# A change to a kernel

A Trainium2 kernel in Tile. Each change is traced through the code before it is run; then its result is given, and at the end why.

## The inputs

From the reference program:

~~~python
D_MODEL = 1024
BATCH = 1
SEQ = 512
DEPTH = 2
N_MIXERS = 2
EXPAND = 2
D_INNER = EXPAND * D_MODEL
HEAD_SIZE = 64
N_HEADS = D_INNER // HEAD_SIZE
LORA_DECAY = 64
LORA_A = 64
LORA_V = 32
N_LERP = 6
CONV_WIDTH = 3
N_RWKV = (DEPTH + 1) // 2
N_CONV = DEPTH // 2
RMS_EPS = 1e-6
GN_EPS = 64e-5
L2_EPS = 1e-12
DEPTH_2 = 1
CHUNK = 64
CONV_DIM = D_MODEL // 2
CONV_WIDTH_2 = 31
N_HEADS_2 = 8
HEAD_DIM = 64
ATT_DIM = N_HEADS_2 * HEAD_DIM
QBLOCK = 128
D_FF = ((8 * D_MODEL + 3 * 256 - 1) // (3 * 256)) * 256
EPS = 1e-6
IN_COLS = 2 * CONV_DIM + 3 * ATT_DIM + 2 * D_MODEL
_drawn_inputs = setup_inputs
def setup_inputs(seed=0):
    out = dict(first_inputs(seed))
    for name, value in second_inputs(seed + 1).items():
        if name != "x":
            out[name + "_2"] = value
    return out
def setup_inputs(seed=0):
    import zlib
    import numpy as np
    out = dict(_drawn_inputs(seed))
    spreads = {}
    factors = {'a_w1': 3.381,
     'a_w2': 3.38,
     'a_lnw': 3.843,
     'a_lnb': 3.817,
     'conv_ln_b_2': 5.103,
     'b_conv_branch_2': 2.964,
     'b_norm': 3.903}
    for name, (base, spread) in spreads.items():
        noise = np.random.default_rng([zlib.crc32(name.encode()), seed]).standard_normal(out[name].shape)
        drawn = base * np.exp(spread * noise) if base else spread * noise
        out[name] = __import__('jax').numpy.asarray(drawn.astype(out[name].dtype))
    for name, factor in factors.items():
        out[name] = (out[name] * factor).astype(out[name].dtype)
    return out
~~~

## The kernel

This version passes the check below. Parts that the changes do not touch are left out, as marked.

~~~python
from contextlib import ExitStack
from functools import partial
import concourse.bass as bass
import concourse.tile as tile
from concourse import mybir
from concourse._compat import with_exitstack
F32 = mybir.dt.float32
F32R = mybir.dt.float32r
I32 = mybir.dt.int32
AF = mybir.ActivationFunctionType
ALU = mybir.AluOpType
AX = mybir.AxisListType
PSUM = bass.MemoryType.PSUM
DRAM = bass.MemoryType.DRAM
P = 128
T = 512
NT = T // P
D = 1024
KD = D // P
DI = 2048
KI = DI // P
C = 64
NC = T // C
# ... lines 24 to 30 left out
class Products:
    def __init__(self, nc, wraw, whl, wx, psum, engines, count=0, run=1):
        self.nc, self.wraw, self.whl, self.wx, self.psum, self.engines = nc, wraw, whl, wx, psum, engines
# ... lines 34 to 36 left out
    def fetch(self, src, nk, nf, twice=False, pool=None):
        nc = self.nc
        i = self.count = self.count + 1
        raw = self.wx.tile([P, 1024], F32, tag="wr", name="wr", bufs=1) if i % 3 == 2 else \
            self.wraw.tile([P, 1024], F32, tag="wr", name="wr")
        src = src.rearrange("(k p) f -> p k f", p=P)
# ... lines 43 to 49 left out
    def high(self, raw, nk, n, pool):
        hi = pool.tile([P, 1024], F32R, tag="wh", name="wh")
        copy = self.nc.scalar.copy(out=hi[:, :n], in_=raw[:, :n])
# ... lines 53 to 56 left out
        lo = pool.tile([P, 1024], F32R, tag="wl", name="wl")
        for eng, sl in zip(self.engines, (slice(0, n // 2), slice(n // 2, n))):
            eng.tensor_tensor(out=lo[:, sl], in0=raw[:, sl], in1=hi[:, sl].bitcast(F32), op=ALU.subtract)
        return tuple(z[:, :n].rearrange("p (k f) -> p k f", k=nk) for z in (hi, lo))
    def load_chunk(self, src, nk, nf, twice=False, pool=None):
        f = self.fetch(src, nk, nf, twice, pool)
        return self.low(self.high(*f), *f)
    def dense_feat(self, ps, src, x, nk):
        nc = self.nc
        xh, xl = x
        wh, wl = self.load_chunk(src, nk, P)
# ... lines 68 to 72 left out
    def feat_group(self, ws, x, late=()):
        nc = self.nc
        xh, xl = x
        late = list(late)
        pss = [self.bank() for _ in ws]
        for half in range(2):
            sl = slice(half * 256, half * 256 + 256)
# ... lines 80 to 87 left out
    def dense_tok(self, pss, src, x, nk, done, tail=1, ahead=(), prep=None):
# ... lines 89 to 92 left out
        def mm(w, c, k, t):
            wh, wl = w
# ... lines 95 to 118 left out
    def out_proj(self, src, x, nk, first, finish, ahead=(), tail=3, prep=None):
# ... lines 120 to 125 left out
def two_block_kernel(ctx, tc, A, out):
# ... lines 127 to 133 left out
    wraw = ctx.enter_context(tc.tile_pool(name="wraw", bufs=2))
    whl = ctx.enter_context(tc.tile_pool(name="whl", bufs=2))
    small = ctx.enter_context(tc.tile_pool(name="small", bufs=2))
    dram = ctx.enter_context(tc.tile_pool(name="dram", bufs=1, space=DRAM))
# ... lines 138 to 140 left out
    def slot(i, dt=F32R, name=None):
        return rc.tile([P, KD, T], dt, tag=f"s{i}", name=name or f"s{i}")
    def split(hi, lo, src):
        copy = nc.scalar.copy(out=hi, in_=src)
# ... lines 145 to 181 left out
    def pack(name, items, pool, psum, prev=None):
        raw = pool.tile([P, P], F32, tag="pk", name=name + "_raw", bufs=4)
# ... lines 184 to 188 left out
        for key in items:
# ... lines 190 to 197 left out
        for key, o in offs.items():
# ... lines 199 to 209 left out
    kbD, zrD, nD = ([dram.tile([P, w], F32, tag=f"{n}{j}", name=f"{n}{j}") for j in range(KI)]
                    for n, w in (("kbD", 1024), ("zrD", 1024), ("nD", T)))
    with ExitStack() as rk_ctx:
# ... lines 213 to 232 left out
        kz = rk_ctx.enter_context(tc.tile_pool(name="kz", bufs=1))
        for name, shape in (("sums", [P, KI // 2, 2, NC, 2]), ("pcl", [P, KI // 2, 2, NC])):
            sconst[name] = kz.tile(shape, F32, tag=name, name=name)
        iv = rk_ctx.enter_context(tc.tile_pool(name="iv", bufs=1))
        shared = dict(xg=[], VU=[], y2=[])
# ... lines 238 to 241 left out
def pre_phase(nc, tc, A, E):
    pack, col, cols, slot, power, hid = (E[k] for k in ("pack", "col", "cols", "slot", "power", "hid"))
    wraw, whl, small, ident, ones, x_v = (E[k] for k in ("wraw", "whl", "small", "ident", "ones", "x_v"))
# ... lines 245 to 251 left out
    with ExitStack() as s:
        hp = s.enter_context(tc.tile_pool(name="hp", bufs=1))
        wx = s.enter_context(tc.tile_pool(name="wx0", bufs=2))
# ... lines 255 to 263 left out
        def lerp(out, idx, k, sl=slice(0, T)):
# ... lines 265 to 399 left out
        class Hidden:
# ... lines 401 to 404 left out
            def step(self, k):
                wh, wl = self.w
# ... lines 407 to 461 left out
        for i, (key, m, a) in enumerate((("a_w0", 0.5, None), ("a_a0", 0.5, None), ("a_ka", 0.5, None),
                                         ("a_ka", -0.5, 1.0))):
# ... lines 464 to 467 left out
        for b in range(0, P, 32):
            src = ident[b:b + 32, b:b + 32].rearrange("p (c u g) -> p c u g", u=1, g=4)
            nc.gpsimd.tensor_copy(out=turned[b:b + 32].rearrange("p c (u g) -> p c u g", g=4),
                                  in_=src.to_broadcast([32, 8, 8, 4]))
        nc.vector.transpose(out=xone, in_=turned)
        ahead["w"] = M.load_chunk(A["a_w_in"][0, 1][:, 0:P], KD, P, pool=whl)
# ... lines 474 to 478 left out
HEADS = (slice(0, 64), slice(64, 128))
# ... lines 480 to 483 left out
class Ops(list):
    def op(self, eng, cost, fn, pri, key, deps=(), use=(), new=(), dma=0.0, mode=None):
        self.append(dict(eng=eng, cost=cost, fn=fn, pri=pri, key=key, deps=deps, use=use, new=new, dma=dma, mode=mode,
                         j=key[0]))
def emit_ops(nc, tc, ops, bufs):
    ET = mybir.EngineType
    order = list_schedule(ops, bufs)
    with tc.manual_schedule(engines={ET.PE, ET.DVE, ET.Activation, ET.Pool, ET.SP}):
        for o in order:
            o["fn"]()
INVERSE = dict(Nq=2, dn=1, X32=1, xtmp=1, Xd=1, X64=2, XT=1, FT=1)
def inverse(nc, E, L, q, pm, deps=()):
    iv, nD, shared = E["iv"], E["nD"], E["shared"]
    rmask, xone = (E["sconst"][k] for k in ("rmask", "xone"))
    S = shared[q] = {}
    op, pri = L.op, 20 if q == 0 else q - 0.5
    def K(*a):
        return (q,) + a
    if "FT" not in shared:
        shared["FT"] = iv.tile([P, 17, 32], F32, tag="FT", name="FT")
        nc.gpsimd.memset(shared["FT"], 0.0)
    FT = shared["FT"]
    def ld_n():
# ... lines 507 to 513 stand in the diff
            nc.scalar.copy(out=N[:, :, 0:32], in_=N[:, :, 32:64])
        return go
    def dn(p):
        def go():
            if p == 0:
                S["dn"] = iv.tile([P, 2, 32, 32], F32, tag="dn", name="dn")
            src = S["N"][:, p].rearrange("p hd cp c -> p c (hd cp)")[:, 0:32, :]
            nc.vector.transpose(out=S["dn"][:, p].rearrange("p i (u g) -> p i u g", g=4),
                                in_=src.rearrange("p c (u o) -> p c u o", o=1).to_broadcast([P, 32, 8, 4]))
        return go
    def x32():
        S["X32"] = iv.tile([P, 2, 8, 32], F32, tag="X32", name="X32")
        nc.scalar.copy(out=S["X32"].rearrange("p j c r -> p j (c r)"),
# ... lines 527 to 530 left out
    def x_mul(i):
        def go():
            if i == 31:
                S["xtmp"] = iv.tile([P, 2, 80], F32, tag="xtmp", name="xtmp")
            w, c = 8 - i // 4, i // 4
            nc.vector.tensor_tensor(out=tmp(i),
                                    in0=S["dn"][:, :, i:i + 1, 0:i].to_broadcast([P, 2, w, i]),
                                    in1=S["X32"][:, :, c:, i:i + 1].to_broadcast([P, 2, w, i]), op=ALU.mult)
        return go
    def x_sub(i):
        def go():
            X = S["X32"][:, :, i // 4:, 0:i]
            nc.vector.tensor_tensor(out=X, in0=X, in1=tmp(i), op=ALU.subtract)
        return go
    for h in range(2):
        op("ACT", 0.6, n_diag(h), pri + 0.1, K("n_diag", h), [K("ld_n")], ["Nq"])
    for p in range(2):
        op("DVE", 1.15, dn(p), pri + 0.1, K("dn", p), [K("n_diag", 0), K("n_diag", 1)],
           ["Nq"] + (["dn"] if p else []), [] if p else ["dn"])
    op("ACT", 0.6, x32, pri, K("x32"), [], [], ["X32"])
    prev = [K("dn", 0), K("dn", 1), K("x32")]
    for i in range(31, 0, -1):
        cst = 0.08 + 2 * i * (8 - i // 4) / 960
        op("DVE", cst, x_mul(i), pri + 0.1, K("x_mul", i), prev,
# ... lines 555 to 558 left out
        def go():
            if p == 0:
                S["Xd"] = iv.tile([P, 2, 8, 32], F32, tag="Xd", name="Xd")
            nc.vector.transpose(out=S["Xd"][:, p].rearrange("p u (c g) -> p c u g", g=4),
                                in_=S["X32"][:, p].rearrange("p c (u g) -> p c u g", g=4))
        return go
    def place(b):
        def go():
            if b == 0:
                S["X64"] = iv.tile([P, 16, C], F32, tag="X64", name="X64", bufs=2)
                S["X"] = S["X64"].rearrange("p (j hd cp) c -> p j hd cp c", j=2, hd=2)
            nc.scalar.activation(out=S["X64"][:, :, 32 * b:32 * b + 32],
                                 in_=S["Xd"].rearrange("p j u c -> p (j u) c"), func=AF.Copy,
                                 scale=rmask[:, b:b + 1])
# ... lines 573 to 583 left out
    def ft_mm():
        N = S["N"].rearrange("p j hd cp c -> p (j hd cp) c")
# ... lines 586 to 591 left out
    def h_out(h):
        def go():
            r = slice(64 * h, 64 * h + 32)
            nc.scalar.activation(out=S["X64"][r, :, 32:64], in_=S["ps_h"][r], func=AF.Copy, scale=-1.0)
        return go
    for p in range(2):
        op("DVE", 0.43, xd(p), pri + 0.1, K("xd", p), prev, ["X32"] + (["Xd"] if p else []), [] if p else ["Xd"])
    for b in range(2):
        op("ACT", 0.6, place(b), pri + 0.1, K("place", b), [K("xd", 0), K("xd", 1)],
           ["Xd"] + (["X64"] if b else []), [] if b else ["X64"])
    op("DVE", 0.69, xt, pri + 0.1, K("xt"), [K("place", 0)], ["X64"], ["XT"])
    op("PE", 0.9, ft_mm, pri + 0.1, K("ft_mm"), [K("xt")], ["Nq", "XT"], ["m"], mode="q")
    op("ACT", 0.6, ft, pri + 0.1, K("ft"), [K("ft_mm")], [("m", "ft_mm")], ["FT"])
    op("PE", 0.9, h_mm, pri + 0.1, K("h_mm"), [K("ft"), K("place", 1)], ["FT", "X64"], ["m"], mode="q")
    for h in range(2):
        op("ACT", 0.6, h_out(h), pri + 0.1, K("h_out", h), [K("h_mm")], [("m", "h_mm"), "X64"])
# ... lines 608 to 614 left out
def gate_input(nc, L, E, key, deps, pri):
    rc, xgD, xg = E["rc"], E["xgD"], E["shared"]["xg"]
    def ld_xg(k):
        def go():
            if k == 0:
                xg.append(rc.tile([P, KD, T], F32R, tag="s2", name="xg_hi"))
                xg.append(rc.tile([P, KD, T], F32R, tag="s3", name="xg_lo"))
            nc.sync.dma_start(out=xg[1][:, k, :].bitcast(F32), in_=xgD[:, k, :])
        return go
    def xg_hi(k):
        def go():
            nc.scalar.copy(out=xg[0][:, k, :], in_=xg[1][:, k, :].bitcast(F32))
        return go
    def xg_lo(k):
        def go():
            nc.vector.tensor_tensor(out=xg[1][:, k, :], in0=xg[1][:, k, :].bitcast(F32),
                                    in1=xg[0][:, k, :].bitcast(F32), op=ALU.subtract)
        return go
    for k in range(KD):
# ... lines 634 to 644 stand in the diff
        def go():
            E["shared"]["VU"].append(iv.tile([P, NC, 2, C], F32, tag=f"VU{p}", name=f"VU{p}"))
            clear_own(nc, E["shared"]["VU"][p], p)
        return go
    def ld_v(p):
        def go():
            v_rows(nc, E["vD"], E["shared"]["VU"][p], p)
        return go
# ... lines 653 to 662 stand in the diff
    gmask = E["sconst"]["gmask"]
    reset, hind, rkind, half, sums, pcl = (E["sconst"][k] for k in ("reset", "hind", "rkind", "half", "sums", "pcl"))
    l2 = E["low_rank"]
    L = Ops()
    op = L.op
    with ExitStack() as s:
        sc = s.enter_context(tc.tile_pool(name="sc1", bufs=1))
        pl = s.enter_context(tc.tile_pool(name="pl", bufs=2, space=PSUM))
        pk = s.enter_context(tc.tile_pool(name="pk", bufs=2, space=PSUM))
        pn = s.enter_context(tc.tile_pool(name="pn", bufs=1, space=PSUM))
        pm = s.enter_context(tc.tile_pool(name="pm1", bufs=1, space=PSUM))
        bufs1 = dict(sg=2, dec=2, inv=1, tha=1, kmod=2, kap=1, ksq=1, kap_p=1, rkp=1, rt=2, N=2)
        def st(shape, name):
            return sc.tile(shape, F32, tag=name, name=name, bufs=bufs1[name])
        def chunks(t):
            return t.rearrange("p (c s) -> p c s", s=C)
        def build(j):
            S = {}
            f0, q, p = j * P, j // 2, j % 2
            mine, other = (slice(0, 4, 3), slice(1, 3)) if p == 0 else (slice(1, 3), slice(0, 4, 3))
            if j == 0:
                S.update(E["ahead"])
            def K(*a):
                return (j,) + a
# ... lines 687 to 690 left out
            for eng, cost, step, pri, key, deps, use, new in (
                    ("SP", 0.3, "load", j - 1.4, K("ld_l2"), [], [], ["l2r"]),
                    ("ACT", 0.31, "high", j - 0.5, K("l2h"), [K("ld_l2")], ["l2r"], ["l2h"]),
                    ("DVE", 0.33, "low", j - 0.5, K("l2l"), [K("l2h")], ["l2r", "l2h"], ["l2l"])):
                op(eng, cost if j else 0.0, partial(l2[step], S, j) if j else (lambda: None), pri, key, deps, use, new,
                   dma=0.7 if j else 0.0)
            def lora(i, x):
                def go():
                    ps = pl.tile([P, T], F32, tag="l", name=f"ps_l{i}")
                    nc.tensor.matmul(ps, S["lh"][:, i, :], x, start=True, stop=False)
                    nc.tensor.matmul(ps, l2lo[:, i, :], x, start=False, stop=True)
                    S[f"l{i}"] = chunks(ps)
                return go
            for i, x in enumerate((hidw, hida)):
                op("PE", 0.46, lora(i, x), j - 0.1 + 0.02 * i, K("lora", i), [K("l2l")], ["l2h", "l2l"], ["l"],
                   mode="w")
# ... lines 707 to 742 left out
            def ld_w(which):
                def go():
                    raw = S["raw", which] = wraw.tile([P, 1024], F32, tag="wr", name="wr")
                    nc.sync.dma_start(out=raw.rearrange("p (k f) -> p k f", k=KD),
                                      in_=A["a_w_in"][0, which][:, f0:f0 + P].rearrange("(k p) f -> p k f", p=P))
                return go
            def w_hi(which):
                def go():
                    S["wh", which] = whl.tile([P, 1024], F32R, tag="wh", name="wh")
                    nc.scalar.copy(out=S["wh", which], in_=S["raw", which])
                return go
            def w_lo(which, hf):
                def go():
                    if hf == 0:
                        S["wl", which] = whl.tile([P, 1024], F32R, tag="wl", name="wl")
                    sl = slice(T * hf, T * hf + T)
                    nc.vector.tensor_tensor(out=S["wl", which][:, sl], in0=S["raw", which][:, sl],
                                            in1=S["wh", which][:, sl].bitcast(F32), op=ALU.subtract)
                return go
            def dense(which, x, k):
                def go():
                    if k == 0:
                        S["ps", which] = pk.tile([P, T], F32, tag="k", name=f"ps_d{which}")
                    wh, wl = (S[n, which].rearrange("p (k f) -> p k f", k=KD) for n in ("wh", "wl"))
# ... lines 767 to 771 left out
            for o, which, x in ((0, 1, xk), (1, 0, xr)):
                p0 = j + 0.5 * o
                early = j == 0 and which == 1
                if early:
                    S["wh", 1], S["wl", 1] = (z.rearrange("p k f -> p (k f)") for z in E["ahead"]["w"])
                def go(f):
                    return (lambda: None) if early else f
                op("SP", 0.0 if early else 0.2, go(ld_w(which)), p0 - 1.3, K("ld_w", which), new=["wr"],
                   dma=0.0 if early else 2.5)
                op("ACT", 0.0 if early else 1.04, go(w_hi(which)), p0 - 0.3, K("w_hi", which), [K("ld_w", which)],
                   [("wr", "ld_w", which)], ["wh"])
                for hf in range(2):
                    op("DVE", 0.0 if early else 0.69, go(w_lo(which, hf)), p0 - 0.25, K("w_lo", which, hf),
                       [K("w_hi", which)] + ([K("w_lo", which, 0)] if hf else []),
                       [("wr", "ld_w", which), ("wh", "w_hi", which)] + ([("wl", "w_lo", which, 0)] if hf else []),
                       [] if hf else ["wl"])
                for k in range(KD):
                    n = KD * o + k
                    op("PE", 0.69, dense(which, x, k), p0 + k / 16, K("dense", n),
                       [K("w_lo", which, k // 4), K("lora", 1)] + ([K("dense", n - 1)] if n else []),
                       [("wh", "w_hi", which), ("wl", "w_lo", which, 0)] + ([("k", "dense", KD * o)] if k else []),
                       ["k"] if k == 0 else [], mode="w")
# ... lines 794 to 797 left out
            def kap():
                S["kap"] = st([P, NC, C], "kap")
                nc.scalar.activation(out=S["kap"], in_=kv(), func=AF.Copy, scale=col("a_kk", j))
            op("ACT", 0.57, kap, j + 0.45, K("kap"), [K("dense", 7)], [("k", "dense", 0)], ["kap"])
            def kmod():
                nc.vector.tensor_tensor(out=S["kmod"], in0=S["kmod"], in1=kv(), op=ALU.mult)
            op("DVE", 0.69, kmod, j + 0.45, K("kmod"), [K("dense", 7), K("kmod0")], [("k", "dense", 0), "kmod"])
            def ksq():
                S["ksq"] = st([P, NC, C], "ksq")
                nc.scalar.activation(out=S["ksq"], in_=S["kap"], func=AF.Square)
            op("ACT", 0.52, ksq, j + 0.48, K("ksq"), [K("kap")], ["kap"], ["ksq"])
            def kap_p():
                S["kap_p"] = st([P, NC, C], "kap_p")
                nc.vector.scalar_tensor_tensor(out=S["kap_p"], in0=S["tha"], scalar=1.0, in1=S["kap"], op0=ALU.add,
                                               op1=ALU.mult)
            op("DVE", 0.69, kap_p, j + 0.48, K("kap_p"), [K("kap"), K("tha")], ["kap", "tha"], ["kap_p"])
            def kb_b():
                nc.vector.tensor_tensor(out=blocks(S["KB"], mine), in0=pairs(S["kap_p"]), in1=pairs(S["inv"]),
                                        op=ALU.mult)
            op("DVE", 0.69, kb_b, j + 0.55, K("kb_b"), [K("kap_p"), K("inv"), K("kb_k")], ["inv", "kap_p", "KB"])
            def kb_k():
                S["KB"] = kz.tile([P, 1024], F32, tag="KB", name="KB", bufs=2)
                nc.vector.tensor_tensor(out=blocks(S["KB"], other), in0=pairs(S["kmod"]), in1=pairs(S["inv"]),
# ... lines 821 to 827 stand in the diff
            def zr_r():
                nc.vector.tensor_tensor(out=blocks(S["ZR"], other), in0=pairs(rv()), in1=pairs(S["dec"][:, :, 1:]),
                                        op=ALU.mult)
            op("DVE", 0.69, zr_r, j + 0.96, K("zr_r"), [K("dense", 15), K("zr_z")], [("k", "dense", 8), "dec", "ZR"])
            def rkp():
                S["rkp"] = st([P, NC, C], "rkp")
                nc.vector.tensor_tensor(out=S["rkp"], in0=rv(), in1=S["kmod"], op=ALU.mult)
            op("DVE", 0.69, rkp, j + 0.98, K("rkp"), [K("dense", 15), K("kmod")], [("k", "dense", 8), "kmod"], ["rkp"])
            def n_mm():
                ps = S["ps_n"] = pn.tile([P, 2, NC, C], F32, tag="n", name="ps_n")
                kb, zr = (S[n].rearrange("p (c s f) -> p c s f", c=NC, s=2) for n in ("KB", "ZR"))
                for c in range(NC):
# ... lines 840 to 843 left out
            op("PE", 0.45, n_mm, j + 1.3, K("n_mm"), [K("kb_b"), K("zr_z")], ["KB", "ZR"], ["n"], mode="q")
# ... lines 845 to 849 left out
            op("DVE", 0.69, n_mask, j + 1.3, K("n_mask"), [K("n_mm")], ["n"], ["N"])
# ... lines 851 to 853 left out
            op("DVE", 0.69, n_scale, j + 1.4, K("n_scale"), [K("n_mask"), K("sums")], ["N", "rt"])
            def store(src, dst):
                def go():
                    t = S[src]
                    nc.sync.dma_start(out=dst[j], in_=t if src != "N" else t.rearrange("p hd cp f -> p (hd cp f)"))
                return go
            op("SP", 0.2, store("KB", kbD), j + 0.9, K("st_kb"), [K("kb_b")], ["KB"], dma=2.5)
            op("SP", 0.2, store("ZR", zrD), j + 1.2, K("st_zr"), [K("zr_r")], ["ZR"], dma=2.5)
            op("SP", 0.2, store("N", nD), j + 1.5, K("st_n"), [K("n_scale")], ["N"], dma=1.3)
            def sums_mm():
                ps = S["ps_s"] = pn.tile([P, 2, NC, 2], F32, tag="s", name="ps_s")
                for c in range(NC):
# ... lines 866 to 870 left out
            op("PE", 1.0, sums_mm, j + 1.31, K("sums_mm"), [K("ksq"), K("rkp")], ["ksq", "rkp"], ["s"], mode="h")
# ... lines 872 to 874 left out
                                        op1=ALU.mult)
                nc.vector.reciprocal(out=rt, in_=rt)
                for h in range(2):
                    c0 = (h + p) % 2
                    nc.vector.tensor_copy(out=sums[HEADS[h], q, 1, 1 - c0::2, :], in_=S["ps_s"][HEADS[h], 1, 1 - c0::2, :])
                    nc.vector.tensor_copy(out=sums[HEADS[h], q, 0, c0::2, :], in_=rt[HEADS[h]])
            op("DVE", 1.0, sums_out, j + 1.35, K("sums"), [K("sums_mm")], ["s"], ["rt"])
# ... lines 882 to 889 stand in the diff
    gmask, sums, pcl = (E["sconst"][k] for k in ("gmask", "sums", "pcl"))
    L = Ops()
    op = L.op
    Q = KI // 2
    with ExitStack() as s:
        sc = s.enter_context(tc.tile_pool(name="sc2", bufs=1))
        pd = s.enter_context(tc.tile_pool(name="pd", bufs=1, space=PSUM))
        pm = s.enter_context(tc.tile_pool(name="pm", bufs=3, space=PSUM))
        pc = s.enter_context(tc.tile_pool(name="pc", bufs=1, space=PSUM))
        def st(shape, name, bufs=1, dt=F32):
            return sc.tile(shape, dt, tag=name, name=name, bufs=bufs)
        gs = [rc.tile([P, KD, T], F32, tag=f"s{b}", name=f"g{b}").rearrange("p k f -> p (k f)") for b in range(2)]
        Vs = E["shared"]["VU"] + [st([P, NC, 2, C], f"VU{b}") for b in (2, 3)]
# ... lines 903 to 906 left out
        def build(q):
            if q:
                inverse(nc, E, L, q, pm)
            S = E["shared"][q]
            def K(*a):
                return (q,) + a
            def G(p):
# ... lines 914 to 922 stand in the diff
                return t.rearrange("p (c s f) -> p c s f", c=NC, s=2)
            def ld_v(p):
                def go():
                    S["VU", p] = Vs[(2 * q + p) % 4]
                    v_rows(nc, vD, S["VU", p], 2 * q + p)
                return go
            def ld_vn():
                S["V"] = st([P, NC, 2, C], "V")
                for p in range(2):
                    v_rows(nc, vD, S["V"], 2 * q + p)
            loaded = q == 0
# ... lines 934 to 943 stand in the diff
                def go():
                    ps = [pm.tile([P, 4, 2, C], F32, tag="m", name=f"ps_g{hd}") for hd in range(2)]
                    S["gps", p, b] = ps
                    kb, zr = chunked(S["KB", p]), chunked(S["ZR", p])
                    for c in range(4 * b, 4 * b + 4):
                        for slot in range(2):
                            for hd in range(2):
# ... lines 951 to 954 left out
                def go():
                    m = gmask[:, 2 * C * p:2 * C * p + 4 * C]
                    nc.vector.tensor_tensor(
                        out=G(p)[:, hd, 4 * b:4 * b + 4, :, :].rearrange("p (a b) s f -> p a (b s f)", b=2),
                        in0=S["gps", p, b][hd].rearrange("p (a b) s f -> p a (b s f)", b=2), in1=over(m, 2),
                        op=ALU.mult)
                return go
            def kbt(p, b):
                def go():
                    ps = S["ps_t", p, b] = pm.tile([P, 4, P], F32, tag="m", name="ps_t")
                    for i in range(4):
                        nc.tensor.transpose(ps[:, i, :], chunked(S["KB", p])[:, 4 * b + i, :, :], ident)
                return go
            def kbt_out(p, b):
                def go():
                    if b == 0:
                        S["KBT", p] = st([P, NC, P], "KBT", 4)
                    nc.scalar.copy(out=S["KBT", p][:, 4 * b:4 * b + 4, :], in_=S["ps_t", p, b])
                return go
# ... lines 974 to 980 stand in the diff
                           [K("gram", p, b)], [("m", "gram", p, b), ("G", "gram", p, 0)])
            for p in range(2):
                for b in range(2):
                    op("PE", 0.44, kbt(p, b), q + 0.5, K("kbt", p, b), [K("gram", p, 1)], [] if loaded else [("KB", "ld_kb", p)],
                       ["m"] + ([] if b else ["KBT"]), mode="w")
                    op("ACT", 0.59, kbt_out(p, b), q + 0.5, K("KBT", p, b), [K("kbt", p, b)],
                       [("m", "kbt", p, b), ("KBT", "kbt", p, 0)])
# ... lines 988 to 1004 left out
            def z_state(c, y):
                def go():
                    for hd, p, u, v in each(c):
                        i, pa = (1 - own(p, c), v) if y else (own(p, c), u)
                        mm(wy(pa, hd, c, y), chunked(S["ZR", p])[HEADS[hd], c, i, :], S["St", c - 1][HEADS[hd], p, :])
                return go
            def wn(c):
                def go():
                    S["Wn"] = st([P, 2, C], "Wn", 2)
                    nc.scalar.activation(out=S["Wn"], in_=S["WY"][:, :, 2 * (c % 4), :], func=AF.Copy, scale=-1.0)
# ... lines 1015 to 1027 left out
                def go():
                    if c == NC - 1:
                        S["us"] = pc.tile([P, 2, 8, C], F32, tag="us", name="us")
                    for hd, p, u, v in each(c):
                        mm(S["us"][u, 0, hd, :], S["X"][u, p, hd, c // 2, :], S["Wn"][u, hd, :], c == NC - 1 and hd == 0)
                return go
            def u_out(c):
                def go():
                    S["U"] = st([P, 2, C], "UU", 2)
                    rn = sums[:, q, 0, c, :].rearrange("p (hd o) -> p hd o", o=1).to_broadcast([P, 2, C])
                    nc.vector.tensor_tensor(out=S["U"], in0=S["us"][:, 0, 0:2, :], in1=rn, op=ALU.mult)
                return go
            def s_add(c):
                def go():
                    for hd, p, u, v in each(c):
                        mm(S["us"][HEADS[hd], p, 2, :], S["KBT", p][u, c, HEADS[hd]], S["U"][u, hd, :])
                return go
            def s_new(c):
                def go():
                    S["St", c] = st([P, 2, C], "St", 2)
                    nc.vector.tensor_tensor(out=S["St", c], in0=S["us"][:, :, 2, :],
                                            in1=pcl[:, q, :, c:c + 1].to_broadcast([P, 2, C]), op=ALU.mult)
                return go
            def y_add(c):
                def go():
                    for hd, p, u, v in each(c):
                        mm(wy(v, hd, c, 1), G(p)[u, hd, c, 1 - own(p, c), :], S["U"][u, hd, :])
                return go
            def y_out(b):
                def go():
                    if b == 0:
                        S["Y"] = st([P, NC, 2, C], "Y", 2)
                    nc.scalar.copy(out=S["Y"][:, 4 * b:4 * b + 4, :, :].rearrange("p c hd f -> p hd c f"),
                                   in_=S["WY"][:, :, 1::2, :])
                return go
            zs = [] if loaded else [("ZR", "ld_zr", p) for p in range(2)]
# ... lines 1064 to 1066 left out
            for c in range(NC):
# ... lines 1068 to 1072 left out
                late = c in (0, 1, 2, 4, 5)
# ... lines 1074 to 1086 left out
                op("PE", 0.26, u_mm(c), e, K("u", c),
# ... lines 1088 to 1090 left out
                   mode="q")
# ... lines 1092 to 1103 left out
                def go():
                    if b == 0:
                        S["mu"], S["var"], S["r"] = (st([P, 2, 8], n, 2) for n in ("mu", "var", "r"))
                    mu = S["mu"][:, b, :]
                    nc.vector.tensor_reduce(out=mu, in_=heads_of("Y", b), axis=AX.X, op=ALU.add)
                    nc.vector.tensor_scalar(out=mu, in0=mu, scalar1=-1.0 / 64, scalar2=None, op0=ALU.mult)
# ... lines 1110 to 1113 left out
                def go():
                    scr = st([P, C], "scr")
                    nc.scalar.activation(out=scr, in_=heads_of("Y", b)[:, u, :], func=AF.Square,
                                         bias=S["mu"][:, b, u:u + 1], accum_out=S["var"][:, b, u:u + 1])
                return go
            def gn(b):
                def go():
                    v, r, mu = (S[n][:, b, :] for n in ("var", "r", "mu"))
                    nc.gpsimd.tensor_scalar(out=v, in0=v, scalar1=1.0 / 64, scalar2=64e-5, op0=ALU.mult, op1=ALU.add)
                    nc.gpsimd.tensor_tensor(out=r, in0=v, in1=mhalf[:, 0:1].to_broadcast([P, 8]), op=ALU.pow)
                    nc.gpsimd.tensor_tensor(out=mu, in0=mu, in1=r, op=ALU.mult)
                return go
            def scale(b, u):
                def go():
                    y = heads_of("Y", b)[:, u, :]
                    nc.scalar.activation(out=y, in_=y, func=AF.Identity, scale=S["r"][:, b, u:u + 1],
                                         bias=S["mu"][:, b, u:u + 1])
                return go
            def bonus(b):
                def go():
                    v = heads_of("V", b)
                    rk = sums[:, q, 1, 4 * b:4 * b + 4, :].rearrange("p c (hd o) -> p (c hd) o", o=1)
                    nc.vector.tensor_tensor(out=v, in0=v, in1=rk.to_broadcast([P, 8, C]), op=ALU.mult)
                return go
            def turn(b):
                def go():
                    for n in "VY":
                        ps = S["t" + n, b] = pm.tile([P, T], F32, tag="m", name="t" + n)
                        for i in range(4):
                            nc.tensor.transpose(ps[:, i * P:(i + 1) * P], S[n][:, 4 * b + i, :, :], ident)
# ... lines 1144 to 1149 left out
                def go():
                    if (p, b) == (0, 0):
                        S["yo"] = st([P, 2, T], "yo")
                    j = 2 * q + p
                    nc.scalar.activation(out=rows_of(p, b), in_=mine(S["tY", b], p), func=AF.Identity,
                                         scale=col("a_lnw", j), bias=col("a_lnb", j))
                return go
            def total(p, b):
                def go():
                    nc.vector.tensor_tensor(out=rows_of(p, b), in0=mine(S["tV", b], p), in1=rows_of(p, b), op=ALU.add)
                return go
            def y_store(p):
                def go():
                    nc.sync.dma_start(out=yD[(2 * q + p) * P:(2 * q + p + 1) * P, :], in_=S["yo"][:, p, :])
                return go
            e = q + 1.8
            for b in range(2):
                op("DVE", 0.9, mean(b), e, K("mean", b), [K("y_out", b)], ["Y"] + (["mu"] if b else []),
# ... lines 1168 to 1175 left out
                op("DVE", 0.69, bonus(b), e, K("bonus", b), [K("ld_vn")], ["V"])
                op("PE", 0.88, turn(b), e, K("turn", b), [K("bonus", b), K("scale", b, 7)], ["V", "Y"], ["m", "m"],
                   mode="w")
                for p in range(2):
                    f = (p, b) == (0, 0)
                    op("ACT", 0.36, affine(p, b), e, K("affine", p, b), [K("turn", b)] + ([] if f else [K("affine", 0, 0)]),
                       [("m", "turn", b)] + ([] if f else ["yo"]), ["yo"] if f else [])
                    op("DVE", 0.45, total(p, b), e, K("total", p, b), [K("affine", p, b)],
                       [("m", "turn", b), "yo"])
            for p in range(2):
                op("SP", 0.2, y_store(p), e, K("y_store", p), [K("total", p, 0), K("total", p, 1)], ["yo"], dma=1.0)
# ... lines 1187 to 1210 stand in the diff
                            S["ps"] = pd.tile([P, T], F32, tag="d", name="ps_g")
                        wh, wl = (S[n].rearrange("p (k f) -> p k f", k=KD) for n in ("wh", "wl"))
                        nc.tensor.matmul(S["ps"], wh[:, k, :], xg[0][:, k, :], start=k == 0, stop=False)
                        nc.tensor.matmul(S["ps"], wh[:, k, :], xg[1][:, k, :], start=False, stop=False)
                        nc.tensor.matmul(S["ps"], wl[:, k, :], xg[0][:, k, :], start=False, stop=k == KD - 1)
                    return go
                def silu():
                    S["sg"] = st([P, T], "sgt", 2)
                    nc.scalar.activation(out=S["sg"], in_=S["ps"], func=AF.Silu)
# ... lines 1220 to 1236 stand in the diff
                tile_ops(i)
        def first_rows():
            S, made = {}, E["shared"]["y2"]
            def ld(i):
                def go():
                    if i == 0:
                        S["in"] = rc.tile([P, KD, T], F32, tag="s0", name="y_in")
                    for b, src in enumerate((yD, sgD)):
                        nc.sync.dma_start(out=S["in"][:, 2 * i + b, :], in_=src[i * P:(i + 1) * P, :])
                return go
            def gated(i):
                def go():
                    y = S["in"][:, 2 * i, :]
                    nc.vector.tensor_tensor(out=y, in0=y, in1=S["in"][:, 2 * i + 1, :], op=ALU.mult)
                return go
            def high(i):
                def go():
                    if i == 0:
                        for b in range(2):
                            made.append(rc.tile([P, KD, T], F32R, tag=f"s{2 + b}", name=f"y_hl{b}"))
                    nc.scalar.copy(out=made[0][:, i, :], in_=S["in"][:, 2 * i, :])
                return go
            def low(i):
                def go():
                    nc.vector.tensor_tensor(out=made[1][:, i, :], in0=S["in"][:, 2 * i, :],
                                            in1=made[0][:, i, :].bitcast(F32), op=ALU.subtract)
                return go
            for i in range(4):
                op("SP", 0.4, ld(i), 40 + i, ("y", "ld", i), [(Q - 2, "y_add", NC - 1)] + ([("y", "ld", 0)] if i else []),
                   dma=2.0)
                op("DVE", 0.69, gated(i), 40 + i, ("y", "gated", i), [("y", "ld", i)])
                op("ACT", 0.6, high(i), 40 + i, ("y", "high", i),
                   [("y", "gated", i), (100 + KI - 1, "dense", 7)] + ([("y", "high", 0)] if i else []))
                op("DVE", 0.69, low(i), 40 + i, ("y", "low", i), [("y", "high", i)])
        for q in range(Q):
# ... lines 1272 to 1274 left out
        emit_ops(nc, tc, L, dict(KB=2, ZR=4, V=1, VU=4, m=3, G=4, KBT=4, wy=1, UU=2, **INVERSE,
                                 Wn=2, us=1, St=2, Y=2, mu=2, yo=1, wr=2, wh=2, wl=2, d=1, sgt=2))
# ... lines 1277 to 1281 left out
def list_schedule(ops, bufs):
# ... lines 1283 to 1317 left out
    end, rings, done_use, order, mode, held, pipe = {}, {}, {}, [], None, set(), 0.0
# ... lines 1319 to 1334 left out
    while True:
# ... lines 1336 to 1340 left out
        held, best = set(), None
# ... lines 1342 to 1372 left out
        if e == "PE":
            if o["mode"] != mode:
                cost += SWITCH
            mode = o["mode"]
# ... lines 1377 to 1399 left out
def post_phase(ctx, tc, A, out, E):
    nc = tc.nc
    col, ident, ones, split, slot = (E[k] for k in ("col", "ident", "ones", "split", "slot"))
    wraw, whl, x_v, after, yD, sgD = (E[k] for k in ("wraw", "whl", "x_v", "after", "yD", "sgD"))
# ... lines 1404 to 1407 left out
    small = ctx.enter_context(tc.tile_pool(name="small2", bufs=2))
    wx = ctx.enter_context(tc.tile_pool(name="wx", bufs=2))
# ... lines 1410 to 1413 left out
    def gain_tile(pool, key, load=True):
# ... lines 1415 to 1450 left out
    def residual_norm(pool, gain, hl, late):
# ... lines 1452 to 1458 left out
        def first(t, ps):
# ... lines 1460 to 1467 left out
    def two_norms(pool, gain, gain2, hl, late):
        s1, s2 = ([sums(n) for _ in range(NT)] for n in ("ss", "ss2"))
        xg = [None] * NT
        def half(t, ps, f):
            sl = slice(f * T, (f + 1) * T)
# ... lines 1473 to 1478 left out
        def first(t, ps):
# ... lines 1480 to 1501 left out
    def post_norm(pool, gain, done):
        ss = [sums("ss") for _ in range(NT)]
        gm = [None] * NT
        def half(t, ps, f):
            sl = slice(f * T, (f + 1) * T)
# ... lines 1507 to 1510 left out
        def first(t, ps):
# ... lines 1512 to 1517 left out
    with ExitStack() as s:
# ... lines 1519 to 1538 left out
        late = []
# ... lines 1540 to 1542 left out
    with ExitStack() as s:
        cp = s.enter_context(tc.tile_pool(name="cp", bufs=1))
# ... lines 1545 to 1547 left out
        with tc.tile_pool(name="cq", bufs=1) as cq:
# ... lines 1549 to 1571 left out
        def src(i):
            return w[:, i * P:(i + 1) * P]
        late = []
        ws = out_proj(A["b_w_out"][0], y2, KI, *two_norms(ep, gain, gain2, hl1, late), [src(i) for i in (4, 0, 5, 1)])
        late = [late[i] for i in (2, 4, 0, 1, 3, 5)]
# ... lines 1577 to 1581 left out
    with ExitStack() as s:
        mp = s.enter_context(tc.tile_pool(name="mp", bufs=1))
        conv = mp.tile([P, 4, T], F32, tag="conv", name="conv")
        at = tuple(mp.tile([P, 4, T], F32R, tag=f"at{i}", name=f"at{i}") for i in range(2))
# ... lines 1586 to 1588 left out
        with tc.tile_pool(name="mq", bufs=1) as mq:
# ... lines 1590 to 1670 left out
("ggg,cg,c", "c,cg,g", "c,cg,g", ",ng,g", "a,g,g", ",g,bbg", ",g,bbb", ",g,bbb")]
            attention(nc, tc, locals() | E)
        with tc.tile_pool(name="mr", bufs=1) as mq:
# ... lines 1674 to 1687 left out
    with ExitStack() as s:
        ep = s.enter_context(tc.tile_pool(name="ep3", bufs=1))
        gpost, gnext = gain_tile(ep, "norm_mix_post_2"), gain_tile(ep, "norm_ffn_pre_2")
        def next_norm(t, gm, r):
            ss = sums("ss2")
            for f in range(2):
                sl = slice(f * T, (f + 1) * T)
# ... lines 1695 to 1703 left out
        late = []
# ... lines 1705 to 1708 left out
    with ExitStack() as s:
# ... lines 1710 to 1713 left out
        with tc.tile_pool(name="fq", bufs=1) as fq:
# ... lines 1715 to 1727 left out
        def finish(t, gm, r):
            for f in range(2):
                sl = slice(f * T, (f + 1) * T)
# ... lines 1731 to 1734 left out
def attention(nc, tc, E):
    qT, kT, vt, at, mq, bank, filler, mark = (E[k] for k in ("qT", "kT", "vt", "at", "mq", "bank", "filler", "mark"))
    tri_neg, ones_neg, cmask, split, table, after = (E[k] for k in ("tri_neg", "ones_neg", "cmask", "split", "table",
                                                                    "after"))
    heads = {}
    def scores(hd):
        hp = slice(64 * (hd % 2), 64 * (hd % 2) + 64)
        i0 = hd // 2
        zs, sps = [None] * NT, [None] * NT
        b13 = bank("z13")
        for i in (0, 1, 3, 2):
# ... lines 1746 to 1750 left out
            if i == 1:
                first = mm
# ... lines 1753 to 1765 left out
    def weights(hd):
        hp = slice(64 * (hd % 2), 64 * (hd % 2) + 64)
        i0 = hd // 2
        zs, sps = heads[hd]
# ... lines 1770 to 1819 left out
~~~

## The check

Each version is built for the chip and then run in the instruction-level simulator with its race detector on. The run must end, and the outputs must be finite and agree with the reference within bounds. A version can fail by a data race, a semaphore race, a deadlock, NaN or inf, wrong values, a read of memory that it has not written, or a refusal by the build. The simulator fills memory that was never written with NaN and refuses most reads of bytes that still belong to an earlier tile. Tile gives a tile its slot at its first write; tiles of one tag take their slots in the order in which the code first writes them, while other ready work may be reordered; a deadlock over slots is found when the kernel is built. The race detector takes semaphore waits and drains, with what follows from them, as order. Queue order serves between TensorE's matmuls and transposes, except in the row-tile case below; on another engine it does not order a compute instruction's write after an earlier compute instruction's read, whatever the distance. It also counts as data races, when nothing orders them, two engines on one PSUM bank and 32-partition quadrant, reads included; two matmuls from different row tiles of one tiling mode into one bank and quadrant; and two Pool instructions in which different Q7 cores both read or both write the same 16 partitions, the cores being counted from each operand's start partition. A wait on an engine's compute instruction covers its earlier compute instructions. Most reads of SBUF or PSUM bytes last written under another tensor's name are refused, padding included.

## Change 1, to the kernel above

~~~diff
--- before.py
+++ after.py
@@ -507,7 +507,7 @@
         S["N"] = iv.tile([P, 2, 2, NT, C], F32, tag="Nq", name="Nq", bufs=2)
         for p in range(2):
             nc.sync.dma_start(out=S["N"][:, p].rearrange("p hd cp f -> p (hd cp f)"), in_=nD[2 * q + p])
-    op("SP", 0.4, ld_n, pri - 1.3, K("ld_n"), deps, [], ["Nq"], dma=2.5)
+    op("SP", 0.4, ld_n, pri - 1.3, K("ld_n"), [(0, n, 0, b) for n in ("gram", "kbt") for b in range(2)] if q == 2 else [(q - 1, "ld_n")] if q > 2 else deps, [], ["Nq"], dma=2.5)
     def n_diag(h):
         def go():
             N = S["N"].rearrange("p j hd cp c -> p (j hd cp) c")[64 * h + 32:64 * h + 64]
@@ -634,11 +634,35 @@
         L.op("SP", 0.2, ld_xg(k), pri, (key, "ld_xg", k), deps, dma=1.2)
         L.op("ACT", 0.62, xg_hi(k), pri, (key, "xg_hi", k), [(key, "ld_xg", k)])
         L.op("DVE", 0.69, xg_lo(k), pri, (key, "xg_lo", k), [(key, "xg_hi", k)])
-def first_loads(nc, L, E):
+def gate_weights(nc, A, E, op, i, S, key, pri, first=(), late=()):
+    wraw, whl = E["wraw"], E["whl"]
+    def K(*a):
+        return (key,) + a
+    def ld_w():
+        S["raw"] = wraw.tile([P, 1024], F32, tag="wr", name="wr")
+        nc.sync.dma_start(out=S["raw"].rearrange("p (k f) -> p k f", k=KD),
+                          in_=A["a_w_in"][0, 3][:, i * P:(i + 1) * P].rearrange("(k p) f -> p k f", p=P))
+    def w_hi():
+        S["wh"] = whl.tile([P, 1024], F32R, tag="wh", name="wh")
+        nc.scalar.copy(out=S["wh"], in_=S["raw"])
+    def w_lo(hf):
+        def go():
+            if hf == 0:
+                S["wl"] = whl.tile([P, 1024], F32R, tag="wl", name="wl")
+            sl = slice(T * hf, T * hf + T)
+            nc.vector.tensor_tensor(out=S["wl"][:, sl], in0=S["raw"][:, sl], in1=S["wh"][:, sl].bitcast(F32),
+                                    op=ALU.subtract)
+        return go
+    op("SP", 0.2, ld_w, pri - 1.0, K("ld_w"), first, [], ["wr"], dma=2.5)
+    op("ACT", 1.04, w_hi, pri - 0.3, K("w_hi"), [K("ld_w")] + list(late), ["wr"], ["wh"])
+    for hf in range(2):
+        op("DVE", 0.69, w_lo(hf), pri - 0.25, K("w_lo", hf), [K("w_hi")] + ([K("w_lo", 0)] if hf else []),
+           ["wr", "wh"] + (["wl"] if hf else []), [] if hf else ["wl"])
+def first_loads(nc, A, L, E):
     S, kz, iv = E["shared"][0], E["kz"], E["iv"]
-    def ld(tag, src, p, bufs):
+    def ld(tag, src, p, own_tag, bufs, pool=kz):
         def go():
-            S[tag, p] = kz.tile([P, 1024], F32, tag=tag, name=tag, bufs=bufs)
+            S[tag, p] = pool.tile([P, 1024], F32, tag=own_tag, name=tag, bufs=bufs)
             nc.sync.dma_start(out=S[tag, p], in_=src[p])
         return go
     def clear(p):
@@ -653,10 +677,14 @@
     for p in range(2):
         L.op("POOL", 1.1, clear(p), -5, (200, "clear", p))
         L.op("SP", 0.4, ld_v(p), 30, (200, "ld_v", p), [(200, "clear", p), (12, "dense", 0)], dma=0.7)
-        L.op("SP", 0.2, ld("KB", E["kbD"], p, 2), 31, (200, "ld_kb", p), [(15, "kb_b")], [], ["KB"], dma=2.5)
-        L.op("SP", 0.2, ld("ZR", E["zrD"], p, 4), 31, (200, "ld_zr", p), [(15, "zr_z"), (200, "ld_kb", p)], [], ["ZR"],
-             dma=2.5)
+        L.op("SP", 0.2, ld("ZR", E["zrD"], p, "ZR0", 2), 29, (200, "ld_zr", p), [(10 + p, "st_zr")], dma=2.5)
+    L.op("SP", 0.2, ld("KB", E["kbD"], 0, "Nq", 2, iv), 29, (200, "ld_kb", 0), [(0, "ld_n"), (12, "st_zr")], [], ["Nq"], dma=2.5)
+    L.op("SP", 0.2, ld("KB", E["kbD"], 1, "KB", 2), 31, (200, "ld_kb", 1), [(15, "kb_b")], [], ["KB"], dma=2.5)
     gate_input(nc, L, E, 200, [(15, "dense", 7)], 30.5)
+    for i in range(2):
+        E["shared"]["gw", i] = {}
+        gate_weights(nc, A, E, L.op, i, E["shared"]["gw", i], 201 + i, 30.2,
+                     [(15, "ld_w", 0)], [(15, "w_lo", 0, 1)])
 def chunk_phase(nc, tc, A, E):
     col, xr, xk, hidw, hida, wraw, whl, hid, kz, kbD, zrD, nD, l2lo = (
         E[k] for k in ("col", "xr", "xk", "hidw", "hida", "wraw", "whl", "hid", "kz", "kbD", "zrD", "nD", "l2lo"))
@@ -821,7 +849,7 @@
                                         op=ALU.mult)
             op("DVE", 0.69, kb_k, j + 0.52, K("kb_k"), [K("kmod"), K("inv")], ["kmod", "inv"], ["KB"])
             def zr_z():
-                S["ZR"] = kz.tile([P, 1024], F32, tag="ZR", name="ZR", bufs=4)
+                S["ZR"] = kz.tile([P, 1024], F32, tag="ZR1", name="ZR", bufs=2)
                 nc.vector.tensor_tensor(out=blocks(S["ZR"], mine), in0=pairs(S["kap"]), in1=pairs(S["dec"][:, :, 0:C]),
                                         op=ALU.mult)
             op("DVE", 0.69, zr_z, j + 0.53, K("zr_z"), [K("kap"), K("dec")], ["kap", "dec"], ["ZR"])
@@ -882,8 +910,8 @@
         for j in range(KI):
             build(j)
         inverse(nc, E, L, 0, pm, [(j, "st_n") for j in range(2)])
-        first_loads(nc, L, E)
-        emit_ops(nc, tc, L, dict(l=2, k=2, s=1, n=1, wr=2, wh=2, wl=2, KB=2, ZR=4, m=1, **bufs1, **INVERSE))
+        first_loads(nc, A, L, E)
+        emit_ops(nc, tc, L, dict(l=2, k=2, s=1, n=1, wr=2, wh=2, wl=2, KB=2, ZR=2, m=1, **bufs1, **INVERSE))
 def scan_phase(nc, tc, A, E):
     col, ident, mhalf, vD, xgD, yD, sgD, kbD, zrD, nD, rc, kz, wraw, whl = (
         E[k] for k in ("col", "ident", "mhalf", "vD", "xgD", "yD", "sgD", "kbD", "zrD", "nD", "rc", "kz", "wraw", "whl"))
@@ -914,9 +942,9 @@
                 g = (2 * q + p) % 4
                 return gs[g // 2][:, g % 2 * 2048:g % 2 * 2048 + 2048].rearrange("p (hd c s f) -> p hd c s f", hd=2,
                                                                                 c=NC, s=2)
-            def ld(tag, src, p, bufs):
-                def go():
-                    S[tag, p] = kz.tile([P, 1024], F32, tag=tag, name=tag, bufs=bufs)
+            def ld(tag, src, p, own_tag):
+                def go():
+                    S[tag, p] = kz.tile([P, 1024], F32, tag=own_tag, name=tag, bufs=2)
                     nc.sync.dma_start(out=S[tag, p], in_=src[2 * q + p])
                 return go
             def chunked(t):
@@ -934,10 +962,11 @@
             if loaded:
                 for p in range(2):
                     S["VU", p] = Vs[p]
+                op("SP", 0.0, lambda: None, -5, K("kb1_there"), dma=5.0)
             for p in range(0 if loaded else 2):
-                op("SP", 0.2, ld("KB", kbD, p, 2), q - 1.4, K("ld_kb", p),
+                op("SP", 0.2, ld("KB", kbD, p, "KB"), q - 1.4, K("ld_kb", p),
                    [] if q == 0 else [(0, "kbt", p, 1)] if q == 1 else [(q - 1, "ld_kb", p)], [], ["KB"], dma=2.5)
-                op("SP", 0.2, ld("ZR", zrD, p, 4), q - 1.4, K("ld_zr", p), [K("ld_kb", p)] + ([(0, "zs", NC - 1, y) for y in range(2)] if q == 2 else []), [], ["ZR"], dma=2.5)
+                op("SP", 0.2, ld("ZR", zrD, p, f"ZR{q % 2}"), q - 1.4, K("ld_zr", p), [K("ld_kb", p)] + ([(0, "zs", NC - 1, y) for y in range(2)] if q == 2 else []), [], ["ZR"], dma=2.5)
                 op("SP", 0.4, ld_v(p), q - 1.3, K("ld_v", p), [(0, "clear"), K("ld_zr", p)], [], ["VU"], dma=0.7)
             op("SP", 0.8, ld_vn, q + 1.3, K("ld_vn"), [(q, "u", 0)], [], ["V"], dma=1.4)
             def gram(p, b):
@@ -974,7 +1003,7 @@
             for p in range(2):
                 for b in range(2):
                     op("PE", 0.9, gram(p, b), q + 0.01 * (2 * p + b), K("gram", p, b),
-                       [], [] if loaded else [("KB", "ld_kb", p), ("ZR", "ld_zr", p)],
+                       [K("kb1_there")] if loaded and p else [], [] if loaded else [("KB", "ld_kb", p), ("ZR", "ld_zr", p)],
                        ["m", "m"] + ([] if b else ["G"]), mode="q")
                     for hd in range(2):
                         op("DVE", 0.69, mask(p, b, hd), q + 0.01 * (2 * p + b), K("mask", p, b, hd),
@@ -1187,24 +1216,10 @@
         xg = E["shared"]["xg"]
         def gate():
             def tile_ops(i):
-                S = {}
+                early = i < 2
+                S = E["shared"]["gw", i] if early else {}
                 def K(*a):
                     return (100 + i,) + a
-                def ld_w():
-                    S["raw"] = wraw.tile([P, 1024], F32, tag="wr", name="wr")
-                    nc.sync.dma_start(out=S["raw"].rearrange("p (k f) -> p k f", k=KD),
-                                      in_=A["a_w_in"][0, 3][:, i * P:(i + 1) * P].rearrange("(k p) f -> p k f", p=P))
-                def w_hi():
-                    S["wh"] = whl.tile([P, 1024], F32R, tag="wh", name="wh")
-                    nc.scalar.copy(out=S["wh"], in_=S["raw"])
-                def w_lo(hf):
-                    def go():
-                        if hf == 0:
-                            S["wl"] = whl.tile([P, 1024], F32R, tag="wl", name="wl")
-                        sl = slice(T * hf, T * hf + T)
-                        nc.vector.tensor_tensor(out=S["wl"][:, sl], in0=S["raw"][:, sl],
-                                                in1=S["wh"][:, sl].bitcast(F32), op=ALU.subtract)
-                    return go
                 def dense(k):
                     def go():
                         if k == 0:
@@ -1220,17 +1235,14 @@
                 def sg_store():
                     nc.sync.dma_start(out=sgD[i * P:(i + 1) * P, :], in_=S["sg"])
                 p0 = 1.2 + i / 2
-                at = max(0.0, (i - 1) * Q / (KI - 1))
-                when = [(int(at), "u_out", int((at % 1) * 8))] if i else []
-                op("SP", 0.2, ld_w, p0 - 1.0, K("ld_w"), [], [], ["wr"], dma=2.5)
-                op("ACT", 1.04, w_hi, p0 - 0.3, K("w_hi"), [K("ld_w")], ["wr"], ["wh"])
-                for hf in range(2):
-                    op("DVE", 0.69, w_lo(hf), p0 - 0.25, K("w_lo", hf), [K("w_hi")] + ([K("w_lo", 0)] if hf else []),
-                       ["wr", "wh"] + (["wl"] if hf else []), [] if hf else ["wl"])
+                at = (i - 2) * Q / (KI - 2)
+                when = [] if early else [(int(at), "u_out", int((at % 1) * 8))]
+                if not early:
+                    gate_weights(nc, A, E, op, i, S, 100 + i, p0, (), [(98 + min(i, 3), "dense", 7)])
                 for k in range(KD):
                     op("PE", 0.69, dense(k), p0 + k / 16, K("dense", k),
-                       [K("w_lo", k // 4)] + ([K("dense", k - 1)] if k else when),
-                       ["wh", "wl"] + (["d"] if k else []), [] if k else ["d"], mode="w")
+                       ([] if early else [K("w_lo", k // 4)]) + ([K("dense", k - 1)] if k else when),
+                       ([] if early else ["wh", "wl"]) + (["d"] if k else []), [] if k else ["d"], mode="w")
                 op("ACT", 0.5, silu, p0 + 0.5, K("silu"), [K("dense", 7)], ["d"], ["sgt"])
                 op("SP", 0.2, sg_store, p0 + 0.5, K("sg_store"), [K("silu")], ["sgt"], dma=1.0)
             for i in range(KI):
~~~

### Trace

1. The hunks in order.
- `ld_n`: new scheduling dependencies for q == 2 and q > 2; it touches tag `Nq` (iv, 2 slots).
- `gate_weights`: a new function holding the moved load, high and low steps; tags `wr`, `wh`, `wl` (2 slots each).
- `first_loads`: ZR for q=0 goes to a new tag `ZR0`, KB for p=0 into iv's `Nq`, KB for p=1 stays in `KB`, and the weights of gates 0 and 1 are loaded there.
- `zr_z`: tag `ZR` with 4 slots becomes `ZR1` with 2. `emit_ops` in the chunk phase takes ZR=2.
- scan `ld`: tags `KB` and `ZR{q % 2}`, 2 slots each. A no-op `kb1_there` is added, on which gram p=1 of q=0 depends.
- gate loop: i < 2 uses the early weights; `at` and `when` are shifted.

2. `Nq` sizes. N is `[P, 2, 2, NT, C]` F32 with NT=4, C=64: 1024 floats, 4096 bytes per partition. The KB tile is `[P, 1024]` F32, also 4096 bytes. A slot holds either without growth, and each DMA writes the whole tile: KB from `src[p]`, N as two halves of 512 columns. No remnant under the other name can be read.

3. `Nq` slots by hand. N0 comes first, because `(200, "ld_kb", 0)` depends on `(0, "ld_n")`; N0 takes slot 0 and KB(0) slot 1. In the scan, N1 takes slot 0, whose N0 readers (`n_diag`, `dn`, `ft_mm`) are all chunk-phase ops. N2 takes slot 1, held by KB(0) until gram(0,0,b) and kbt(0,0,b) have read it. Does the scan's scheduler know? Its ring starts fresh with Nq=2 and would see two free slots. The list `[(0, n, 0, b) for n in ("gram", "kbt") for b in range(2)]` expands to (0,"gram",0,0), (0,"gram",0,1), (0,"kbt",0,0), (0,"kbt",0,1), which match `K("gram", p, b)` and `K("kbt", p, b)` at q=0, p=0. So N2's DMA is emitted after every reader of KB(0).

4. Could N2 be emitted before N1, since q=2 lacks a dependency on `(1, "ld_n")`? Then N2 takes slot 0 and N1 slot 1, both already past the KB(0) readers because N2 itself waited for them. N3 depends on `(2, "ld_n")`, and the ring of 2 makes it wait for the release of the oldest. q=7 follows the same pattern. No hole in either order.

5. `KB` slots. The chunk phase writes 16 tiles; KB14 is in slot 0 and KB15 in slot 1. KB(1) waits for `(15, "kb_b")`, which comes after `kb_k` of 15 allocated, so KB(1) takes slot 0. In the scan, q=1 p=0 takes slot 1, whose KB15 users (`n_mm`, `st_kb`) are in the chunk phase. q=1 p=1 takes slot 0, and its dependency `(0, "kbt", p, 1)` with p=1 places it after the last reader of KB(1): kbt depends on gram(0,1,1). Is gram(0,1,0) also before it? It allocates `G` for the pair in block 0, and ranks ahead by `0.01 * (2 * p + b)`; mask b=1 uses `("G", "gram", p, 0)`. If p=1 were loaded first it would take slot 1 and p=0 slot 0, after the same kbt; still ordered. q=2 p=0 takes slot 1, guarded by the ring of 2 through `("KB", "ld_kb", p)`.

6. `ZR` slots. q=0 holds both slots of `ZR0`, never written before, loaded after `(10 + p, "st_zr")`. Its source `zrD[p]` was stored at j=p, far earlier. q=1 uses `ZR1`, whose ZR14 and ZR15 readers lie in the chunk phase. q=2 returns to `ZR0`: the printed dependency `[(0, "zs", NC - 1, y) for y in range(2)] if q == 2` keeps it behind q=0's reads. q=3 goes to `ZR1`, and the scan's ring of 4 counts q1p0, q1p1, q2p0, q2p1, then q3p0 waits for q1p0. That is exactly the tile in the first `ZR1` slot. q=4 waits for q2 in `ZR0`. Ring and real slots agree.

7. Does ZR=2 in the chunk phase lock? `zr_z(j)` needs ZR(j-2), released by `zr_r`, `n_mm` and `st_zr` of j-2. Those wait on ops of j-2 or earlier j, `n_mm` also through `n`, `N` and `sums`. `kap` has one buffer and `zr_z(j)` is among its readers, so j+1 cannot overtake. No cycle in the printed lines. Space: 4 slots of 4 KiB become 2 + 2.

8. Gate weights in the chunk phase. `ld_w` of key 201 depends on `(15, "ld_w", 0)`; key `K("ld_w", which)` with which=0 exists and is the later of the two loads at j=15 (which=1 has lower `p0`). `late` is `(15, "w_lo", 0, 1)`, which exists. So wr, wh and wl of gates 0 and 1 follow w(15,1) and w(15,0) in the rings: gate 0 waits for the dense products of (15,1), gate 1 for those of (15,0), all inside this phase. Operands are the moved ones: ACT copies F32 to F32R in SBUF, DVE subtracts with a bitcast. Both are SBUF tensors over all 128 partitions, so the Trainium skill's rule on two Vector inputs starting in different quadrants is met.

9. Who writes `S["wh"]` before early `dense` reads it? `E["shared"]["gw", i]` is filled when the chunk phase's `emit_ops` runs the functions; scan takes the same dictionary. `ps` and `sg` are still set by dense k=0 and `silu`. The tuple key does not collide with the integers q.

10. The `wh`/`wl` handover in the scan. The fresh ring sees two free slots, while gates 0 and 1 hold both. i=2: `98 + min(2, 3)` = 100, so w_hi waits for (100,"dense",7), the last reader of gate 0. i=3: 101, gate 1. i=4 and i=15: 101 again, plus the ring, which makes i=4 wait for i=2. Could gate 1 hold the first slot? Keys 201 and 202 have equal priority, 201 is appended first and its ring slot frees first. The tie rule stands in left-out lines of `list_schedule`; nothing printed reverses it. Dense 100 has `p0` 1.2 against 1.7, so gate 0 also finishes first. `wl` follows `w_hi` in the same order. `wr` needs no extra wait, its readers having run in the chunk phase.

11. `when`: Q=8, KI=16. i=2 gives at=0, (0,"u_out",0); i=8 gives 3.43, (3,"u_out",3); i=15 gives 7.43, (7,"u_out",3). All lie inside q 0..7 and c 0..7. Early gates have no dependency beyond the `d` bank, and xg was made in the chunk phase by `gate_input`. `(100 + KI - 1, "dense", 7)` still exists for `high`.

12. `kb1_there`: an empty function with a modelled DMA of 5.0; only order changes. KB(1)'s data is awaited through the tile itself. Calls match: `first_loads(nc, A, L, E)`, and in it `ld` is called with five positional values plus iv once, and with `ZR0` or `KB`'s own tag and 2 in its other calls.

13. Weighing. No fault is met. The riskiest new access is N2's load over KB(0) in `Nq` slot 1, closed by the gram and kbt dependencies in `ld_n`; next is i=2's `wh` over gate 0, closed by `[(98 + min(i, 3), "dense", 7)]`. The residual risk is a slot-order tie in unseen scheduler lines. The forecast is that the version will pass.

Verdict before the run: it passes the check (chance of passing: 87 in 100).

### Result

The version passed the check. It also gave the right result on a Trainium2 chip.

## Why change 1 passed

A near version deadlocked:

~~~text
DeadlockException: Deadlock detected!
Tile KB_4656 (needed by I-4657, InstDMACopy from kernel.py::948) is waiting for a slot of tag 'KB' (without tag= or offset=, a tile's tag is its name) of pool 'kz' (bufs=2); all of that tag's slots are held by KB_4028, KB_4102.
Tile wh_4268 (needed by I-4269, InstTensorCopy from kernel.py::647) is waiting for a slot of tag 'wh' (without tag= or offset=, a tile's tag is its name) of pool 'whl' (bufs=2); all of that tag's slots are held by wh_3785, wh_4095.
If the tiles on a line above must be live at the same time, raise bufs= for their tag or give some of them another tag.
[cut]
~~~

From that version to this one:

~~~diff
--- before.py
+++ after.py
@@ -1239,5 +1239,5 @@
                 when = [] if early else [(int(at), "u_out", int((at % 1) * 8))]
                 if not early:
-                    gate_weights(nc, A, E, op, i, S, 100 + i, p0, (), [(98 + i, "dense", 7)] if i < 4 else [])
+                    gate_weights(nc, A, E, op, i, S, 100 + i, p0, (), [(98 + min(i, 3), "dense", 7)])
                 for k in range(KD):
                     op("PE", 0.69, dense(k), p0 + k / 16, K("dense", k),
~~~

The change could most easily have broken at the `wh` slots carried from one phase into the next. The first two gates' weights are now made in the chunk phase, so their tiles hold both `wh` slots of `whl` when the scan starts. The scan's `emit_ops` counts with its own `wh=2`, and the early `dense` ops no longer list "wh" among their uses, so that count cannot see them. The only guard is the dependency `[(98 + min(i, 3), "dense", 7)]`, passed as `late` to `w_hi`: i = 2 waits for gate 0's last product, and every i from 3 up waits for gate 1's.

In the near version the dependency was empty from i = 4. While i = 3 waits for gate 1, one counted slot looks free, so `w_hi` of a later gate can be ordered ahead of gate 1's products. The message fits: `wh_4268`, needed by an InstTensorCopy, waits while `wh_3785` and `wh_4095` hold both slots. Likely they are gate 1's early tile and gate 2's tile. The `KB_4656` line is likely a consequence, since the `late` expression alone differs. The rule, that a tile needs a free slot of its tag, comes from the message. The near version gave no program.

The trace in hindsight. The forecast was right. Step 10 decided it, by naming `98 + min(i, 3)`.

Its words "plus the ring, which makes i=4 wait for i=2" hold only once i = 3 has taken its counted slot. The scan counts two `wh` slots, and i = 2 fills one. While i = 3 waits for (101, "dense", 7), the other looks free, so the ring alone does not hold i = 4 back. The 101 dependency does, and the near version fell without it. Step 13 then named the line only for i = 2 over gate 0, a case that the near version kept.

Step 10's tie between gates 0 and 1 rested on left-out lines of `list_schedule`, and step 7's freedom from a lock partly on left-out ones. The build settles both for slots.

To carry over. When tiles made in one scheduled phase still hold a tag's slots in the next, and the next phase's slot count starts fresh, check that every later allocation that could be ordered early depends on the old tiles' last readers, not only the first few.
